# Feed-forward stage start: earlier weight pool and prefetch, fused operand preparation, a reordered first pair of Strassen column blocks, and a regrouped output projection

A Trainium2 kernel in Tile, reviewed for correctness before it was run.

## The reference

~~~python
import jax, jax.numpy as jnp
from jax import lax
import numpy as np
D_MODEL = 1024
BATCH = 1
SEQ = 1024
DEPTH = 2
N_A = DEPTH // 2
N_B = DEPTH - N_A
HEAD_DIM = 64
MEM_LEN = 256
N_MEM_HEADS = 4
MEM_WIDTH = N_MEM_HEADS * HEAD_DIM
MIX_WIDTH = D_MODEL - MEM_WIDTH
CONV_CH = MIX_WIDTH
CONV_WIDTH = 31
N_FOX_HEADS = MIX_WIDTH // HEAD_DIM
D_FF = 2816
FFN_CONV_WIDTH = 3
BLOCK_Q = 128
RMS_EPS = 1e-6
LN_EPS = 1e-5
kernel_name = "yoco_conformer_fox_hybrid"
def rmsnorm(x, g):
    xf = x.astype(jnp.float32)
    y = xf * lax.rsqrt(jnp.mean(xf * xf, axis=-1, keepdims=True) + RMS_EPS)
    return (y * g.astype(jnp.float32)).astype(x.dtype)
def layernorm(x, g, b):
    xf = x.astype(jnp.float32)
    mu = jnp.mean(xf, axis=-1, keepdims=True)
    var = jnp.mean(jnp.square(xf - mu), axis=-1, keepdims=True)
    y = (xf - mu) * lax.rsqrt(var + LN_EPS)
    return (y * g.astype(jnp.float32) + b.astype(jnp.float32)).astype(x.dtype)
def causal_dwconv(x, w, b):
    width, ch = w.shape
    y = lax.conv_general_dilated(
        x, w[:, None, :].astype(x.dtype), window_strides=(1,),
        padding=((width - 1, 0),), dimension_numbers=("NWC", "WIO", "NWC"),
        feature_group_count=ch)
    return y + b
def conformer_conv(u, b_glu, w_dw, b_dw, ln_g, ln_b):
    u = u + b_glu
    a, gate = jnp.split(u, 2, axis=-1)
    v = a * jax.nn.sigmoid(gate)
    v = causal_dwconv(v, w_dw, b_dw)
    v = layernorm(v, ln_g, ln_b)
    return jax.nn.silu(v)
def memory_attention(q, mem_k, mem_v):
    b, s, _ = q.shape
    qh = q.reshape(b, s, N_MEM_HEADS, HEAD_DIM)
    kh = mem_k.reshape(b, -1, N_MEM_HEADS, HEAD_DIM)
    vh = mem_v.reshape(b, -1, N_MEM_HEADS, HEAD_DIM)
    logits = jnp.einsum("bshd,bmhd->bhsm", qh, kh).astype(jnp.float32) * (HEAD_DIM ** -0.5)
    p = jax.nn.softmax(logits, axis=-1).astype(vh.dtype)
    o = jnp.einsum("bhsm,bmhd->bshd", p, vh)
    return o.reshape(b, s, MEM_WIDTH)
def forgetting_attention(q, k, v, cum_logf):
    b, s, h, dh = q.shape
    scale = dh ** -0.5
    outs = []
    for i in range(s // BLOCK_Q):
        q0 = i * BLOCK_Q
        kend = q0 + BLOCK_Q
        qb = q[:, q0:kend]
        kb = k[:, :kend]
        vb = v[:, :kend]
        logits = jnp.einsum("bqhd,bkhd->bhqk", qb, kb).astype(jnp.float32) * scale
        logits = logits + cum_logf[:, :, q0:kend, None] - cum_logf[:, :, None, :kend]
        qpos = q0 + jnp.arange(BLOCK_Q)
        kpos = jnp.arange(kend)
        logits = jnp.where(kpos[None, :] <= qpos[:, None], logits, -jnp.inf)
        p = jax.nn.softmax(logits, axis=-1).astype(vb.dtype)
        outs.append(jnp.einsum("bhqk,bkhd->bqhd", p, vb))
    return jnp.concatenate(outs, axis=1)
def conv_ffn(h, w_up, w_dw, b_dw, w_down):
    u = h @ w_up
    u = causal_dwconv(u, w_dw, b_dw)
    gate, val = jnp.split(u, 2, axis=-1)
    return (jax.nn.silu(gate) * val) @ w_down
def setup_inputs(seed: int = 0) -> dict:
    key = jax.random.key(seed)
    ks = jax.random.split(key, 24)
    f32 = jnp.float32
    nrm = lambda k, shape, scale: jax.random.normal(k, shape, f32) * scale
    gain = lambda k, shape: 1.0 + 0.05 * jax.random.normal(k, shape, f32)
    d = D_MODEL
    return {
        "x": jax.random.normal(ks[0], (BATCH, SEQ, d), f32),
        "mem": jax.random.normal(ks[1], (BATCH, MEM_LEN, d), f32),
        "g_mix": gain(ks[2], (DEPTH, d)),
        "w_in_a": nrm(ks[3], (N_A, d, 2 * CONV_CH + MEM_WIDTH), d ** -0.5),
        "b_glu": nrm(ks[4], (N_A, 2 * CONV_CH), 0.02),
        "w_dw_a": nrm(ks[5], (N_A, CONV_WIDTH, CONV_CH), CONV_WIDTH ** -0.5),
        "b_dw_a": nrm(ks[6], (N_A, CONV_CH), 0.02),
        "ln_g": gain(ks[7], (N_A, CONV_CH)),
        "ln_b": nrm(ks[8], (N_A, CONV_CH), 0.02),
        "g_kv": gain(ks[9], (d,)),
        "w_kvf": nrm(ks[10], (d, 2 * MIX_WIDTH + N_FOX_HEADS), d ** -0.5),
        "b_f": 2.0 + 0.5 * jax.random.normal(ks[11], (N_FOX_HEADS,), f32),
        "w_in_b": nrm(ks[12], (N_B, d, MIX_WIDTH + MEM_WIDTH), d ** -0.5),
        "g_mem": gain(ks[13], (d,)),
        "w_mem_kv": nrm(ks[14], (DEPTH, d, 2 * MEM_WIDTH), d ** -0.5),
        "w_out": nrm(ks[15], (DEPTH, d, d), d ** -0.5),
        "g_ffn": gain(ks[16], (DEPTH, d)),
        "w_up": nrm(ks[17], (DEPTH, d, 2 * D_FF), d ** -0.5),
        "w_dw_f": nrm(ks[18], (DEPTH, FFN_CONV_WIDTH, 2 * D_FF), FFN_CONV_WIDTH ** -0.5),
        "b_dw_f": nrm(ks[19], (DEPTH, 2 * D_FF), 0.02),
        "w_down": nrm(ks[20], (DEPTH, D_FF, d), D_FF ** -0.5),
        "g_final": gain(ks[21], (d,)),
    }
def reference(x, mem, g_mix, w_in_a, b_glu, w_dw_a, b_dw_a, ln_g, ln_b, g_kv, w_kvf, b_f,
              w_in_b, g_mem, w_mem_kv, w_out, g_ffn, w_up, w_dw_f, b_dw_f, w_down, g_final):
    bsz, seq, _ = x.shape
    mem_n = rmsnorm(mem, g_mem)
    k_sh = v_sh = cum_logf = None
    for l in range(DEPTH):
        h = rmsnorm(x, g_mix[l])
        mem_k, mem_v = jnp.split(mem_n @ w_mem_kv[l], 2, axis=-1)
        if l < N_A:
            p = h @ w_in_a[l]
            u, q_mem = p[..., :2 * CONV_CH], p[..., 2 * CONV_CH:]
            mix = conformer_conv(u, b_glu[l], w_dw_a[l], b_dw_a[l], ln_g[l], ln_b[l])
        else:
            if l == N_A:
                hk = rmsnorm(x, g_kv)
                kvf = hk @ w_kvf
                k_sh = kvf[..., :MIX_WIDTH].reshape(bsz, seq, N_FOX_HEADS, HEAD_DIM)
                v_sh = kvf[..., MIX_WIDTH:2 * MIX_WIDTH].reshape(bsz, seq, N_FOX_HEADS, HEAD_DIM)
                f_logit = (kvf[..., 2 * MIX_WIDTH:] + b_f).astype(jnp.float32)
                cum_logf = jnp.cumsum(jax.nn.log_sigmoid(f_logit), axis=1).transpose(0, 2, 1)
            p = h @ w_in_b[l - N_A]
            q, q_mem = p[..., :MIX_WIDTH], p[..., MIX_WIDTH:]
            q = q.reshape(bsz, seq, N_FOX_HEADS, HEAD_DIM)
            mix = forgetting_attention(q, k_sh, v_sh, cum_logf).reshape(bsz, seq, MIX_WIDTH)
        mem_o = memory_attention(q_mem, mem_k, mem_v)
        x = x + jnp.concatenate([mix, mem_o], axis=-1) @ w_out[l]
        x = x + conv_ffn(rmsnorm(x, g_ffn[l]), w_up[l], w_dw_f[l], b_dw_f[l], w_down[l])
    return rmsnorm(x, g_final)
_drawn_inputs = setup_inputs
def setup_inputs(seed=0):
    import zlib
    import numpy as np
    out = dict(_drawn_inputs(seed))
    spreads = {}
    factors = {'b_glu': 4.116,
     'ln_b': 4.655,
     'g_kv': 3.131,
     'g_mem': 8.0,
     'b_dw_f': 2.984,
     'b_dw_a': 4.19,
     'ln_g': 2.985}
    for name, (base, spread) in spreads.items():
        noise = np.random.default_rng([zlib.crc32(name.encode()), seed]).standard_normal(out[name].shape)
        drawn = base * np.exp(spread * noise) if base else spread * noise
        out[name] = __import__('jax').numpy.asarray(drawn.astype(out[name].dtype))
    for name, factor in factors.items():
        out[name] = (out[name] * factor).astype(out[name].dtype)
    return out
~~~

## The kernel before

This version passed the check below.

Parts that the change does not touch are left out, as marked.

~~~python
from contextlib import ExitStack, contextmanager
import numpy as np
import concourse.bass as bass
import concourse.tile as tile
from concourse import mybir
F32 = mybir.dt.float32
F32R = mybir.dt.float32r
BF16 = mybir.dt.bfloat16
AF = mybir.ActivationFunctionType
ALU = mybir.AluOpType
AX = mybir.AxisListType
P = 128
S = 1024
HS = 512
D = 1024
KD = D // P
DH = 64
MEM = 256
CONV = 768
CT = CONV // P
CW = 31
DFF = 2816
NF = DFF // P
FW = 3
NFOX = 12
NMH = 4
VP = 260
RMS_EPS = 1e-6
LN_EPS = 1e-5
SCALE = DH ** -0.5
NEG = -1e30
_VECS = [
# ... lines 33 to 37 left out
_VOFF = {}
# ... lines 39 to 42 left out
NVEC = _o
class Trunk:
# ... lines 45 to 54 left out
    def issue_after(self, ins):
        if ins is None:
            yield
        else:
            with self.tc.issue_after(ins):
                yield
    def vec(self, name, j=0, n=1):
        o = _VOFF[name] + j
        return self.vecs[:, o:o + n]
    def split(self, hi, lo, src, lo_eng=None, scale=None):
        nc = self.nc
        if scale is None:
# ... lines 67 to 71 left out
    def load_w(self, src, shape, gains=None, name="w", pools=None, lo_eng=None):
        nc = self.nc
        ph, pl = pools or ((self.main, "wh", None), (self.main, "wl", None))
        raw = self.main.tile([P] + shape, F32, tag="raw", name=f"{name}_raw", bufs=self.NRAW)
        nc.sync.dma_start(raw, src)
        hi = ph[0].tile([P] + shape, F32R, tag=ph[1], name=f"{name}_hi", bufs=ph[2])
        lo = pl[0].tile([P] + shape, F32R, tag=pl[1], name=f"{name}_lo", bufs=pl[2])
# ... lines 79 to 92 left out
    def nt(self, nm, w=HS):
        return self.main.tile([P, HS], F32, tag="nt", name=f"n{nm}")[:, :w]
    def bcast_row(self, col, nb, tag="b1"):
        nc = self.nc
        ps = self.ps.tile([P, nb * P], F32, tag=tag, name="bc") if isinstance(tag, str) else tag
# ... lines 98 to 101 left out
    def rstd_cols(self, acc, nb, n, eps, ps=None):
        nc = self.nc
        if ps is None:
            ps = self.ps.tile([P, nb], F32, tag="b1", name="st")
# ... lines 106 to 109 left out
    def rstd(self, ps, nb, n, eps):
        nc = self.nc
        sd = self.main.tile([P, 4], F32, tag="sd", name="sd")
        nc.scalar.activation(sd[:, :nb], ps, AF.Sqrt, bias=eps, scale=1.0 / n)
        r = self.main.tile([P, 4], F32, tag="rs", name="rs")
        nc.vector.reciprocal(r[:, :nb], sd[:, :nb])
        return r[:, :nb]
    def sum_squares(self, xs, w=HS, eng=None, tmp=None, two=None):
        nc = self.nc
        tmp = tmp or self.nt
# ... lines 120 to 130 left out
        return accs[0]
    def split_gain(self, hi, lo, x, gain):
        nc = self.nc
        if gain is None:
# ... lines 135 to 139 left out
    def htile(self, nm):
        return self.main.tile([P, HS], F32R, tag="h", name=nm)
    def normed(self, nm, gain, tmp1=None):
# ... lines 143 to 147 left out
        rb = self.main.tile([P, S], F32, tag="rb", name="rb")
# ... lines 149 to 158 left out
    def mem_k(self, mh, ml, rb, ks, wk):
        nc = self.nc
        ksh, ksl = ks
        for ct in range(2):
            wh, wl = wk[ct]
            ps = self.ps.tile([P, MEM], F32, tag="b1", name="mk")
# ... lines 165 to 173 left out
    def mem_v(self, mh, ml, rc, vs, wv):
        nc = self.nc
        for kb in range(2):
            ps = self.ps.tile([P, NMH, DH], F32, tag="b1", name="mv")
# ... lines 178 to 190 left out
    def mem_attention(self, qps, rb, ct, ks, vs, unit, half, put, tags, marks):
# ... lines 192 to 205 left out
        for e in range(2):
            hd = 2 * ct + e
            for hf in range(2):
                p = unit([P, 4, MEM], F32, "mp")
                nm = self.main.tile([P, 4], F32, tag="nm", name="nm")
                sm = self.main.tile([P, 4], F32, tag="sm", name="sm")
                for i2 in range(2):
                    ps = self.ps.tile([P, 2, MEM], F32, tag=tags[0], name="ms")
# ... lines 214 to 222 left out
                r = self.main.tile([P, 4], F32, tag="r", name="r")
# ... lines 224 to 226 left out
                po = self.ps.tile([P, HS], F32, tag=tags[2], name="mo")
                for kb in range(2):
                    pth = half(F32R, "mth")
                    ptl = half(F32R, "mtl")
                    pt = self.ps.tile([P, HS], F32, tag=tags[1], name="mt")
# ... lines 232 to 236 left out
                    nc.tensor.matmul(po, lhsT=vs[:, kb, hd], rhs=pth, start=kb == 0, stop=False)
                    mm = nc.tensor.matmul(po, lhsT=vs[:, kb, hd], rhs=ptl, start=False, stop=kb == 1)
                self.mark(mm, marks[4])
                put(e, hf, po)
# ... lines 241 to 243 left out
    def mark(self, mm, weight=1.0):
# ... lines 245 to 247 left out
        self.budget += self.rate * weight
        while self.budget >= 1 and self.fill:
            self.budget -= 1
            with self.issue_after(self.marks[-self.lag] if len(self.marks) >= self.lag else None):
                self.fill.pop(0)()
    def drain_fill(self, n=None):
        for _ in range(len(self.fill) if n is None else min(n, len(self.fill))):
            self.fill.pop(0)()
    def fold_rows(self, dst, po, e, tmp):
        nc = self.nc
# ... lines 258 to 262 left out
    def dup2(self, a, b):
        self.nc.sync.dma_start(a.bitcast(F32), b.bitcast(F32))
    def load_wo(self, l, m, n=KD):
        return self.load_w(self.wout[l, m, :, :n], [n, P], name=f"wo{l}{m}")
    def load_wm(self, l, u):
        return self.load_w(self.wout[l, 4 * u:4 * u + 4, :, CT:].rearrange("m p k c -> p m k c"), [4, KD - CT, P],
                           name=f"wm{l}{u}")
    def out_part(self, m, hf, w, mh, ml, order):
        wh, wl = w
        sl = slice(hf * HS, (hf + 1) * HS)
        ps = self.ps.tile([P, HS], F32, tag="b1", name="op")
        self.mm3(ps, [(wh[:, k], wl[:, k], mh[hf][k], ml[hf][k]) for k in order])
        self.nc.vector.tensor_tensor(self.x[m][:, sl], self.x[m][:, sl], ps, op=ALU.add)
    def chain(self, out, a, b, start):
        nc = self.nc
        ah, al = a
        bh, bl = b
        n = len(bh)
        for k in range(n):
            for j, (w, h) in enumerate(((ah, bh), (ah, bl), (al, bh))):
                mm = nc.tensor.matmul(out, lhsT=w[:, k], rhs=h[k], start=start and k == 0 and j == 0,
                                      stop=k == n - 1 and j == 2, skip_group_check=True)
        return mm
    def ffn_operands(self, l, fp, between):
        nc = self.nc
        K2 = KD // 2
        gain = f"g_ffn{l}"
        x = self.x
        h0, h1 = slice(0, HS), slice(HS, S)
        names = ("B11", "B21", "B22", "T1", "T2", "T3", "T4")
        ops = {n: ([None] * K2, [None] * K2) for n in names}
        def op(n, k):
            for i in range(2):
                if n in ("T1", "T2", "T3"):
                    t = fp.tile([P, HS], F32R, tag="h2", name=f"f{n}{i}{k}", bufs=6 * K2)
                else:
                    t = self.htile(f"f{n}{i}{k}")
                ops[n][i][k] = t
            return ops[n][0][k], ops[n][1][k]
        for n, o in (("B11", 0), ("B21", K2)):
            for k in range(K2):
                self.split_gain(*op(n, k), x[k + o][:, h0], self.vec(gain, k + o))
        for hf, sl in enumerate((h0, h1)):
            for k in range(KD):
                nc.sync.dma_start(self.d_x[:, k, sl], x[k][:, sl])
        accs = [self.sum_squares([x[k][:, sl] for k in range(KD)], two=5 if i else None)
                for i, sl in enumerate((h0, h1))]
        for k in range(K2):
            g, g2 = self.vec(gain, k), self.vec(gain, k + K2)
            x11, x12, x21, x22 = x[k][:, h0], x[k][:, h1], x[k + K2][:, h0], x[k + K2][:, h1]
            nc.scalar.activation(x11, x11, AF.Copy, scale=g)
            nc.vector.scalar_tensor_tensor(x12, x12, g, x11, op0=ALU.mult, op1=ALU.subtract)
            self.split_gain(*op("B22", k), x22, g2)
            nc.vector.scalar_tensor_tensor(x22, x22, g2, x12, op0=ALU.mult, op1=ALU.subtract)
            self.split(*op("T2", k), x22, lo_eng=nc.vector)
            self.split(*op("T1", k), x12)
            nc.gpsimd.tensor_tensor(x11, x22, x11, op=ALU.subtract)
            nc.vector.scalar_tensor_tensor(x21, x21, g2, x22, op0=ALU.mult, op1=ALU.subtract)
            self.split(*op("T3", k), x11)
            self.split(*op("T4", k), x21, lo_eng=nc.vector)
        between()
        return ops, accs
    def ffn(self, l):
        nc, tc = self.nc, self.tc
        K2 = KD // 2
        def unit(nm):
            return self.main.tile([P, S], F32, tag="x", name=f"f{nm}")
        with tc.tile_pool(name=f"up{l}", bufs=1) as fp:
            no = [0]
            def left(src):
                i, j = divmod(no[0], 2)
                no[0] += 1
                if j == 0:
                    if i % 4 < 3:
                        w = [self.main.tile([P, KD, P], F32R, tag=t, name=f"f{t}") for t in ("wh", "wl")]
                    else:
                        w = [fp.tile([P, KD, P], F32R, tag=t, name=f"f{t}") for t in ("wh2", "wl2")]
                    self.pair = w
                hi, lo = (w[:, j * K2:(j + 1) * K2] for w in self.pair)
                self.split(hi, lo, src)
                return hi, lo
            lo4, hi4 = slice(0, K2), slice(K2, KD)
            raws = {}
            def load(c):
                if c >= NF or c in raws:
                    return
                a = self.main.tile([P, KD, P], F32, tag="raw", name="wa", bufs=self.NRAW)
                b = fp.tile([P, KD, P], F32, tag="raw2", name="wb", bufs=2)
                nc.sync.dma_start(a, self.wup[l, c])
                nc.sync.dma_start(b, self.wup[l, c + NF])
                raws[c] = a, b
            st = {}
            def sums(c):
                a, b = raws[c]
                s12 = unit("s12").rearrange("p (k c) -> p k c", k=KD)
                s4 = self.nt("s4").rearrange("p (k c) -> p k c", k=K2)
                g = nc.gpsimd
                g.tensor_tensor(s12[:, lo4], b[:, lo4], b[:, hi4], op=ALU.add)
                g.tensor_tensor(s12[:, hi4], s12[:, lo4], a[:, lo4], op=ALU.subtract)
                g.tensor_tensor(b[:, lo4], a[:, lo4], b[:, lo4], op=ALU.subtract)
                g.tensor_tensor(s4, a[:, hi4], s12[:, hi4], op=ALU.subtract)
                st[c] = {"A": {"S1": s12[:, lo4], "S2": s12[:, hi4], "S3": b[:, lo4], "S4": s4,
                               "A11": a[:, lo4], "A12": a[:, hi4], "A22": b[:, hi4]}}
            load(0)
            ops, accs = self.ffn_operands(l, fp, lambda: (sums(0), load(1)))
            ybanks = self.ps.tile([P, 2, HS], F32, tag="b2b", name="uY")
            rb = self.main.tile([P, S], F32, tag="rb", name="rb")
            h0, h1 = slice(0, HS), slice(HS, S)
            def rstd_rows():
                ps = self.ps.tile([P, 2, HS], F32, tag="b2a", name="st")
                for hf in range(2):
                    sl = slice(hf * HS, (hf + 1) * HS)
                    r = self.rstd_cols(accs[hf], 4, D, self.eps_rms, ps[:, hf, :4])
                    nc.scalar.copy(rb[:, sl], self.bcast_row(r, 4, ps[:, hf]))
            def p(c, n, a, b, bank, start):
                d = st[c]
                if start:
                    d[bank] = (ybanks[:, c % 2] if bank == "Y" else
                               self.ps.tile([P, HS], F32, tag=f"c{2 * (bank == 'V') + c % 2}", name="u" + bank))
                self.chain(d[bank], left(d["A"][a]), ops[b], start)
                return d, d[bank]
            def p1(c):
                d = st[c]
                d["v"] = unit("uv")
                d["g"] = unit("ug")
                d, X = p(c, 1, "A11", "B11", "X", True)
                nc.scalar.copy(d["v"][:, h0], X)
            def p6(c):
                d, Y = p(c, 6, "S2", "T2", "Y", True)
                nc.vector.tensor_tensor(d["g"][:, h1], Y, d["v"][:, h0], op=ALU.add)
            def p5(c):
                d, V = p(c, 5, "S1", "T1", "V", True)
                nc.vector.tensor_tensor(d["v"][:, h1], V, d["v"][:, h0], op=ALU.add)
            def p2(c):
                d, X = p(c, 2, "A12", "B21", "X", False)
                if c == 0:
                    return
                nc.vector.tensor_tensor(d["g"][:, h0], X, rb[:, h0], op=ALU.mult)
                if c + 1 < NF:
                    sums(c + 1)
                    load(c + 2)
            def late2(c):
                d = st[c]
                nc.vector.tensor_tensor(d["g"][:, h0], d["X"], rb[:, h0], op=ALU.mult)
            def p7(c):
                d, Y = p(c, 7, "S3", "T3", "Y", False)
                nc.vector.tensor_tensor(d["v"][:, h1], Y, d["v"][:, h1], op=ALU.add)
                nc.vector.tensor_tensor(d["v"][:, h1], d["v"][:, h1], rb[:, h1], op=ALU.mult)
            def p3(c):
                d, V = p(c, 3, "S4", "B22", "V", False)
                nc.vector.tensor_tensor(V, V, d["g"][:, h1], op=ALU.add)
                nc.vector.tensor_tensor(d["g"][:, h1], V, rb[:, h1], op=ALU.mult)
                d["y"] = conv(c, 0)
            def p4(c):
                d, Y = p(c, 4, "A22", "T4", "Y", False)
                nc.vector.tensor_tensor(Y, Y, d["v"][:, h0], op=ALU.add)
                nc.vector.tensor_tensor(d["v"][:, h0], Y, rb[:, h0], op=ALU.mult)
                y = conv(c, 1)
                sg = d["y"]
                nc.vector.tensor_tensor(sg, sg, y, op=ALU.mult)
                nc.sync.dma_start(self.d_g[c], sg)
                del st[c]
            def conv(c, s):
                j = c + NF * s
                u = st[c]["gv"[s]]
                y = self.ps.tile([P, S], F32, tag="b2a", name="y")
                wd = f"w_dwf{l}"
                nc.scalar.activation(y, u, AF.Identity, bias=self.vec(f"b_dwf{l}", j), scale=self.vec(wd, FW * j + 2))
                nc.vector.scalar_tensor_tensor(y[:, 1:], u[:, :S - 1], self.vec(wd, FW * j + 1), y[:, 1:],
                                               op0=ALU.mult, op1=ALU.add)
                nc.vector.scalar_tensor_tensor(y[:, 2:], u[:, :S - 2], self.vec(wd, FW * j), y[:, 2:],
                                               op0=ALU.mult, op1=ALU.add)
                if s == 0:
# ... lines 436 to 439 left out
            p1(0)
            sums(1)
            load(2)
            p1(1)
            p2(0)
            X = st[1]["X"]
            self.chain(X, left(st[1]["A"]["A12"]), ops["B21"], False)
            rstd_rows()
            late2(0)
            late2(1)
            for f, c in ((p6, 0), (p5, 0), (p6, 1), (p7, 0), (p5, 1), (p3, 0), (p7, 1), (p4, 0), (p3, 1)):
                f(c)
                if f == p7 and c == 0:
                    sums(2)
                    load(3)
            for c in range(2, NF):
                for f, i in ((p1, 0), (p4, -1), (p6, 0), (p5, 0), (p2, 0), (p7, 0), (p3, 0)):
                    f(c + i)
            p4(NF - 1)
        with tc.tile_pool(name=f"dn{l}", bufs=1) as fp:
            self.ps.n, self.ps.ring = 0, ("c0", "c1", "c2", "c3", "b2a", "b2b")
            gs = {}
            G, N0 = 4, 3
            def prep(c):
                w = self.load_w(self.wdn[l, c], [D], name=f"wd{l}",
                                pools=None if c < N0 else ((fp, "dh", 7), (fp, "dl", 7)))
                g = self.main.tile([P, S], F32, tag="raw", name="g", bufs=self.NRAW)
                nc.sync.dma_start(g, self.d_g[c])
                hs = []
                for hf in range(2):
                    hi, lo = self.htile("gh"), self.htile("gl")
                    self.split(hi, lo, g[:, hf * HS:(hf + 1) * HS])
                    hs.append((hi, lo))
                gs[c] = (hs, w)
            def add_x(k, hf):
                xs = self.nt("xs")
                sl = slice(hf * HS, (hf + 1) * HS)
                nc.sync.dma_start(xs, self.d_x[:, k, sl])
                nc.vector.tensor_tensor(self.x[k][:, sl], self.x[k][:, sl], xs, op=ALU.add)
            def down_part(ts, m, hf, q=slice(0, HS), first=False):
                ps = self.ps.tile([P, HS], F32, tag="b1", name="dn")[:, :q.stop - q.start]
# ... lines 481 to 486 left out
            def down(cs):
                ts = [gs.pop(c) for c in cs]
                for hf in range(2):
                    for m in range(KD):
# ... lines 491 to 493 left out
            def down_final(cs):
                ts = [gs.pop(c) for c in cs]
                Q = 2 * P
                accs = fp.tile([P, 4, Q], F32, tag="y", name="facc", bufs=2)
                sqs = fp.tile([P, 4, Q], F32, tag="y", name="fsq", bufs=2)
                rows, queue = {}, []
                def scale(i, k):
                    sl = slice(i * Q, (i + 1) * Q)
                    nc.vector.scalar_tensor_tensor(self.x[k][:, sl], self.x[k][:, sl], self.vec("g_final", k), rows[i],
                                                   op0=ALU.mult, op1=ALU.mult)
                    nc.sync.dma_start(self.out[:, k, sl], self.x[k][:, sl])
                for i in range(4):
# ... lines 506 to 519 left out
                    tmp = self.ps.tile([P, 2, HS], F32, tag="b2", name="fin")
# ... lines 521 to 536 left out
    def layer_a(self):
        nc, tc = self.nc, self.tc
        stack = ExitStack()
        def unit(shape, dt, nm):
            return self.main.tile(shape, dt, tag="x", name=f"a{nm}")
        ws = {}
        def load(j):
            if j not in ws:
                ws[j] = self.load_w(self.wia[j], [KD, P], name=f"wia{j}")
            return ws[j]
        with tc.tile_pool(name="pm", bufs=1) as pm:
            mem = pm.tile([P, KD, MEM], F32, tag="mem", name="mem")
            mh = pm.tile([P, KD, MEM], F32R, tag="mh", name="mh")
            ml = pm.tile([P, KD, MEM], F32R, tag="ml", name="ml")
            def load2(src, n):
                w = src.shape[-1]
                raws = []
                for u in range(2):
                    raws.append(self.main.tile([P, n // 2, w], F32R, tag="h", name="mraw"))
                    nc.sync.dma_start(raws[u].bitcast(F32), src[:, u * n // 2:(u + 1) * n // 2])
                def split(pools):
                    hi, lo = (p[0].tile([P, n, w], F32R, tag=p[1], name="mw" + p[1], bufs=p[2]) for p in pools)
# ... lines 559 to 565 left out
            def ptmp(nm, w=HS):
                return pm.tile([P, HS], F32, tag="t", name=f"p{nm}", bufs=4)[:, :w]
            def mtmp(nm, w):
                return pm.tile([P, w], F32, tag="tm", name=f"m{nm}", bufs=3)
# ... lines 570 to 589 left out
            def normed(hf):
# ... lines 591 to 593 left out
                tmp = self.ps.tile([P, 2, HS], F32, tag="b2", name="xn")
# ... lines 595 to 608 left out
            mrb = pm.tile([P, MEM], F32, tag="mrb", name="mrb")
# ... lines 610 to 614 left out
            ks1 = tuple(pm.tile([P, NMH, MEM], F32R, tag=f"ks{i}", name=f"ks1{i}") for i in range(2))
            vs1 = pm.tile([P, 2, NMH, P], F32R, tag="vs", name="vs1")
# ... lines 617 to 620 left out
            vs0 = self.main.tile([P, 2, NMH, P], F32R, tag="rb", name="vs0")
# ... lines 622 to 630 left out
        pb = stack.enter_context(tc.tile_pool(name="pa2", bufs=1))
        vts = []
        for t in range(CT):
            v = pb.tile([P, CW - 1 + S], F32, tag="v", name=f"v{t}", bufs=CT)
            nc.gpsimd.memset(v[:, :CW - 1], 0.0)
            vts.append(v)
        wth = pb.tile([P, CT * CW], F32R, tag="wth", name="wth")
        wtl = pb.tile([P, CT * CW], F32R, tag="wtl", name="wtl")
# ... lines 639 to 643 left out
        def mtile(dt, nm):
            return pb.tile([P, HS], dt, tag="mt", name=nm, bufs=3)
        def conv_steps(t):
# ... lines 647 to 652 left out
            def start():
                d["vh"] = pb.tile([P, CW - 1 + S], F32R, tag="vh", name="vh")
                d["vl"] = pb.tile([P, CW - 1 + S], F32R, tag="vl", name="vl")
                self.split(d["vh"], d["vl"], v, lo_eng=nc.vector)
                with self.later(self.LATER):
                    y = d["y"] = pb.tile([P, 2, HS], F32, tag="yp", name="yp", bufs=2)
                    for hf in range(2):
                        nc.scalar.activation(y[:, hf], v[:, hf * HS + ne:hf * HS + ne + HS], AF.Identity,
                                             bias=self.vec("b_dwa", t), scale=w(ne))
                        for j in range(ne + 1, np_):
                            c = pb.tile([P, HS], F32, tag="ct", name="ct", bufs=2)
# ... lines 664 to 678 left out
            def tap(j, hfs):
                if j == 0 and hfs[0] == 0:
                    d["pe"] = self.ps.tile([P, 2, HS], F32, tag="b2", name="cpe")
                    d["g"] = {}
                if j not in d["g"]:
                    g = d["g"][j] = pb.tile([P, 2, P], F32R, tag="dg", name="dg", bufs=8)
# ... lines 685 to 708 left out
        def memattn(ct):
            w = load(2 * CT + ct)
            us = []
            for hf in range(2):
                us.append(self.ps.tile([P, HS], F32, tag=f"c{2 + hf}", name="uq"))
# ... lines 714 to 719 left out
        def glu_steps(t):
            sgs = []
            d = {}
            def step(i):
# ... lines 724 to 729 left out
                if kk == 0:
                    d["u"] = self.ps.tile([P, HS], F32, tag=f"c{hf}", name="ua" if val else "ug")
                half(ws[j], d["u"], hf, [2 * kk, 2 * kk + 1])
                if kk == 3:
# ... lines 734 to 739 left out
                    else:
                        sg = pb.tile([P, HS], F32, tag="sg", name="sg", bufs=2)
# ... lines 742 to 757 left out
        self.drain_fill()
        mxh, mxl = [[None] * KD, [None] * KD], [[None] * KD, [None] * KD]
        def mx(hf, k):
            mxh[hf][k] = self.htile(f"mxh{hf}{k}")
            mxl[hf][k] = self.htile(f"mxl{hf}{k}")
            return mxh[hf][k], mxl[hf][k]
        for ct in range(2):
            for hf in range(2):
                self.split(*mx(hf, CT + ct), outs[ct][:, hf * HS:(hf + 1) * HS])
        wm = [self.load_wm(0, u) for u in range(2)]
        for k in range(KD):
            self.x[k] = self.main.tile([P, S], F32, tag="x", name=f"x1{k}")
            nc.sync.dma_start(self.x[k], self.xT[:, k])
        def mem_step(m, hf):
            wh, wl = wm[m // 4]
            ps = self.ps.tile([P, HS], F32, tag=f"c{2 + m % 2}", name="om")
            sl = slice(hf * HS, (hf + 1) * HS)
            self.mm3(ps, [(wh[:, m % 4, j], wl[:, m % 4, j], mxh[hf][CT + j], mxl[hf][CT + j]) for j in range(2)])
            nc.vector.tensor_tensor(self.x[m][:, sl], self.x[m][:, sl], ps, op=ALU.add)
        stats = self.ps.tile([P, 2, HS], F32, tag="b2", name="lst")
        def lnorm(hf):
            sl = slice(hf * HS, (hf + 1) * HS)
            ys = [vts[t][:, sl] for t in range(CT)]
            mb = self.ps.tile([P, HS], F32, tag=f"c{hf}", name="mean")
# ... lines 782 to 784 left out
            self.mark(mm)
            st = stats[:, hf, :4]
            for t in range(CT):
                nc.vector.tensor_tensor(ys[t], ys[t], mb, op=ALU.subtract)
                sq = self.nt("lsq")
                nc.scalar.activation(sq, ys[t], AF.Square)
                for j in range(4):
                    mm = nc.tensor.matmul(st[:, j:j + 1], lhsT=sq[:, j * P:(j + 1) * P], rhs=self.ones1,
                                          start=t == 0 and j == 0, stop=t == CT - 1 and j == 3)
                self.mark(mm)
            r = self.rstd(st, 4, CONV, self.eps_ln)
            rb_ = self.bcast_row(r, 4, f"c{hf}")
            self.mark(self.last_bc)
            for t in range(CT):
                nc.vector.tensor_tensor(ys[t], ys[t], rb_, op=ALU.mult)
                nc.scalar.activation(ys[t], ys[t], AF.Silu, bias=self.vec("ln_b", t), scale=self.vec("ln_g", t))
                self.split(*mx(hf, t), ys[t], lo_eng=nc.gpsimd if t % 2 else nc.vector)
        self.set_fill([lambda m=m, hf=hf: mem_step(m, hf) for hf in range(2) for m in range(KD)], self.MRATE, self.MLAG)
        lnorm(0)
        lnorm(1)
        self.drain_fill()
        for hf in range(2):
            for m in (0, 4, 1, 5, 2, 6, 3, 7):
                self.out_part(m, hf, self.load_wo(0, m, CT), mxh, mxl, range(CT))
        stack.close()
    def layer_b(self):
        nc, tc = self.nc, self.tc
        stack = ExitStack()
        pc = stack.enter_context(tc.tile_pool(name="pc", bufs=1))
        self.ps.ring = ("c2", "c3")
        def pth(dt, nm):
            return pc.tile([P, HS], dt, tag="pt", name=nm, bufs=6)
        wqm = self.load_w(self.wib[CT], [KD, P], gains=self.vec("g_mix1", 0, KD), name="wqm0")
        xh, xl, rb, cols = self.normed("b", None, tmp1=lambda nm, w: pth(F32, nm))
        self.ps.ring = ("c0", "c1", "c2", "c3")
        for k in range(KD):
            nc.sync.dma_start(self.d_x[:, k], self.x[k])
        def unit(shape, dt, nm):
            return self.main.tile(shape, dt, tag="x", name=f"b{nm}")
        def ptile(w=HS):
            return pc.tile([P, HS], F32, tag="ps", name="ps", bufs=4)[:, :w]
# ... lines 826 to 835 left out
        def memattn(ct):
            w = wqm if ct == 0 else self.load_w(self.wib[CT + ct], [KD, P], gains=self.vec("g_mix1", 0, KD),
                                                name=f"wqm{ct}")
            hs = []
            for hf in range(2):
                u = self.ps.tile([P, HS], F32, tag=f"c{hf}", name="pq")
# ... lines 842 to 844 left out
            def put(e, hf, po):
                self.fold_rows(o[hf], po, e, self.nt("fr"))
                if e == 1:
                    nc.sync.dma_start(self.d_mix[CT + ct, :, hf * HS:(hf + 1) * HS], o[hf])
            self.mem_attention(hs, rb, ct, ks1, vs1, unit, pth, put, ("b2", "c2", "c3"), self.VMARKS)
        fl = pc.tile([P, KD, NFOX], F32, tag="fl", name="fl")
        pv = ExitStack()
        vp = pv.enter_context(tc.tile_pool(name="pv", bufs=1))
        wv = {}
        def load_v(pc_):
            if pc_ < 3 and pc_ not in wv:
                wv[pc_] = [self.load_w(self.wv[pc_, u], [4, VP], gains=self.vec("g_kv", 4 * u, 4), name=f"wv{pc_}{u}",
                                       pools=((vp, "vh", 4), (vp, "vl", 4))) for u in range(2)]
        def v_steps(pc_):
            d = {}
            def step(i):
# ... lines 861 to 864 left out
                if kk == 0:
                    d["ps"] = self.ps.tile([P, VP], F32, tag=f"c{t % 2}", name="vps")
# ... lines 867 to 873 left out
                if kk == 3:
                    r = cols[hf][:, ti:ti + 1]
                    vo = vp.tile([P, 4, P], F32R, tag="vo", name="vo", bufs=3)
# ... lines 877 to 891 left out
        pb = stack.enter_context(tc.tile_pool(name="pb", bufs=1))
        st = []
        for e in range(2):
            d = {n: pb.tile([P, S], F32R, tag=f"{n}{e}", name=f"{n}{e}") for n in ("q1", "q2", "k1", "k2")}
# ... lines 896 to 901 left out
        kqv, ws = {}, {}
        def load(u):
            t, n = u // 2, "kq"[u % 2]
            if t < CT and (t, n) not in ws:
# ... lines 906 to 908 left out
        def kq_steps(t):
            d = kqv[t] = {}
            def step(i):
# ... lines 912 to 917 left out
                if k == 0:
                    d["u"] = self.ps.tile([P, HS], F32, tag="c1" if t == 0 and hf else "c0", name="pq")
# ... lines 920 to 931 left out
        sc = [pc.tile([P, N96], F32, tag=f"s{i}", name=f"sc{i}") for i in range(4)]
# ... lines 933 to 945 left out
        for hf in range(2):
            pl = self.ps.tile([NFOX, HS], F32, tag="b1", name="lft")
# ... lines 948 to 966 left out
        def prep(t, e):
# ... lines 968 to 980 left out
            vs = pb.tile([P, KD, P], F32R, tag="vsf", name="vsf", bufs=2)
            nc.sync.dma_start(vs.bitcast(F32), self.d_v[h // 4, :, h % 4])
            return vs
        def scores(e, i):
            d = st[e]
            kr = slice(0, DH + 4) if e == 0 else slice(0, P)
            L = P * (i + 1)
# ... lines 988 to 991 left out
            ps = self.ps.tile([P, 2, HS], F32, tag="b2", name="fs")
# ... lines 993 to 1001 left out
            nm = self.main.tile([P, 4], F32, tag="nm", name="nm")[:, 0:1]
# ... lines 1003 to 1005 left out
            sm = self.main.tile([P, 4], F32, tag="sm", name="sm")[:, 0:1]
            nc.scalar.activation(po, src, AF.Exp, bias=nm, accum_out=sm)
            r = self.main.tile([P, 4], F32, tag="r", name="r")[:, 0:1]
# ... lines 1009 to 1015 left out
        ftring = [self.ps.tile([P, 2, 2 * P], F32, tag=f"c{i}", name="ft") for i in (1, 2)]
        foring = self.ps.tile([P, 2, 2 * P], F32, tag="c3", name="fo")
        def values(e, I, p0, p1, vs, o):
            po = foring[:, I % 2]
            for jj in range(I + 1):
# ... lines 1021 to 1043 left out
        def finish(it):
            (t, e, I), p0, p1 = it
            o = pc.tile([P, 2 * P], F32, tag="mix", name="mix", bufs=3)
# ... lines 1047 to 1056 left out
        EARLY = self.EARLY
        mxh, mxl = [[None] * KD, [None] * KD], [[None] * KD, [None] * KD]
        wos = {}
        def load_mix(k):
            src = self.main.tile([P, S], F32, tag="raw", name="mr", bufs=self.NRAW)
# ... lines 1062 to 1067 left out
        def load_x(k):
            self.x[k] = self.main.tile([P, S], F32, tag="x", name=f"x2{k}")
            nc.sync.dma_start(self.x[k], self.d_x[:, k])
        def out_loads():
            wos[0] = self.load_wo(1, 0)
            for k in (6, 7, 0):
                load_mix(k)
            for k in range(EARLY):
                load_x(k)
            for k in (1, 2, 3):
                load_mix(k)
            for m in range(1, EARLY):
                wos[m] = self.load_wo(1, m)
        def out_steps():
            ks = [6, 7, 0, 1, 2, 3]
            d = {}
            def step(m, hf, j):
                k = ks[j]
                sl = slice(hf * HS, (hf + 1) * HS)
                wh, wl = wos[m]
                if j == 0:
                    d["u"] = self.ps.tile([P, HS], F32, tag="c0", name="op")
                self.mm3(d["u"], [(wh[:, k], wl[:, k], mxh[hf][k], mxl[hf][k])], start=j == 0, stop=j == len(ks) - 1)
                if j == len(ks) - 1:
                    nc.vector.tensor_tensor(self.x[m][:, sl], self.x[m][:, sl], d["u"], op=ALU.add)
            return [lambda m=m, hf=hf, j=j: step(m, hf, j) for m in range(EARLY) for hf in range(2)
                    for j in range(len(ks))]
        for n, (t, e, I) in enumerate(its):
            i = n % 8
            if n == self.OLOAD:
# ... lines 1098 to 1103 left out
            p0 = scores(e, 2 * I)
            p1 = scores(e, 2 * I + 1)
            pend.append(((t, e, I), p0, p1))
            if len(pend) > self.LOOK:
                finish(pend.pop(0))
            if t + 1 < CT:
                if i == self.PREP[0]:
# ... lines 1111 to 1116 left out
        wos[EARLY] = self.load_wo(1, EARLY)
        self.ps.n = 0
        for k in range(EARLY, KD):
            load_x(k)
        order = [6, 7, 0, 1, 2, 3, 4, 5]
        for m in range(EARLY, KD - 2):
            w = wos.get(m) or self.load_wo(1, m)
            for hf in range(2):
                self.out_part(m, hf, w, mxh, mxl, order)
            if m == EARLY:
                for m0 in range(EARLY):
                    for hf in range(2):
                        self.out_part(m0, hf, wos[m0], mxh, mxl, order[-2:])
        ws = [self.load_wo(1, m) for m in (KD - 2, KD - 1)]
        for hf in range(2):
            for j, m in enumerate((KD - 2, KD - 1)):
                self.out_part(m, hf, ws[j], mxh, mxl, order)
        stack.close()
    NRAW = 2
    EARLY = 2
    OLOAD = 40
    OFILL = 40
    VMARKS = (1.1, 1.0, 1.1, 0.7, 0)
    VFIRST = 0
    FMARKS = (1.0, 0.0, 1.0)
    ORD = (8, 8, 12, 8, 4, 12)
    MARKS = (0.7, 1.5, 0.7, 1.2, 0.5)
    MRATE = 2
    MLAG = 3
    ALO = [(0, 3), (0, 4), (0, 6), (1, 1), (1, 3), (1, 4)]
    TWO = 5
    WEARLY = 0
    FLAG = 15
    FDVE = 4
    G = 2
    NPE = (6, 5, 5, 5, 6, 8)
    AHEAD = 20
    ORATE = 0.9
    NPOOL = (9, 9, 6, 10, 9, 13)
    ARATE = 3.5
    ALAG = 3
    AFIRST = 8
    LATER = 100
    LAG = 2
    VLAG = 3
    VRATE = 3.0
    GENG = staticmethod(lambda nc: nc.gpsimd)
    LOENG = staticmethod(lambda nc: nc.vector)
    RATE = 0.8888888888888888
    LOOK = 1
    PREP = (5, 7)
    NORMACT = (1, 3)
    def run(self):
        nc, tc, ctx = self.nc, self.tc, self.ctx
        cp = ctx.enter_context(tc.tile_pool(name="const", bufs=1))
        self.ps = ctx.enter_context(tc.tile_pool(name="ps", bufs=2, space=bass.MemoryType.PSUM))
        dr = ctx.enter_context(tc.tile_pool(name="dr", bufs=1, space=bass.MemoryType.DRAM))
        self.vecs = cp.tile([P, NVEC], F32, name="vecs")
        nc.scalar.dma_start(self.vecs, self.vecs_d)
        self.ident = cp.tile([P, P], F32, name="ident")
        self.bf = cp.tile([P, NFOX], F32, name="bf")
        self.identb = cp.tile([P, P], BF16, name="identb")
        self.maskb = cp.tile([P, P], BF16, name="maskb")
        self.ones1 = cp.tile([P, 1], F32, name="ones1")
        nc.vector.memset(self.ones1, 1.0)
        warm = cp.tile([P, 1], F32, name="warm")
        nc.scalar.copy(warm, self.ones1)
        self.inv_conv = cp.tile([P, 1], F32, name="inv_conv")
        nc.vector.memset(self.inv_conv, 1.0 / CONV)
        self.eps_rms = cp.tile([P, 1], F32, name="eps_rms")
        nc.vector.memset(self.eps_rms, RMS_EPS)
        self.eps_ln = cp.tile([P, 1], F32, name="eps_ln")
        nc.vector.memset(self.eps_ln, LN_EPS)
        self.d_x = dr.tile([P, KD, S], F32, name="d_x")
        self.d_ks = [dr.tile([P, NMH, MEM], F32, name=f"d_ks{i}") for i in range(2)]
        self.d_vs = dr.tile([P, 2, NMH, P], F32, name="d_vs")
        self.d_v = dr.tile([3, P, 4, KD, P], F32, name="d_v")
        self.d_c = dr.tile([NFOX, 4, S], F32, name="d_c")
        self.d_mix = dr.tile([KD, P, S], F32, name="d_mix")
        self.d_g = dr.tile([NF, P, S], F32, name="d_g")
        main = self.main_pool = ctx.enter_context(tc.tile_pool(name="main", bufs=1))
        class M:
            BUFS = {"x": KD, "h": 4 * KD, "wh": 3, "wl": 3, "nt": 3, "rb": 1, "sd": 2, "rs": 4, "nm": 4, "sm": 4,
                    "r": 4}
            @staticmethod
            def tile(shape, dt, tag, name, bufs=None):
                return main.tile(shape, dt, tag=tag, name=name, bufs=bufs or M.BUFS[tag])
        self.main = M
        class PS:
            ring, n, m = ("c0", "c1", "c2", "c3"), 0, 0
            @staticmethod
            def tile(shape, dt, tag, name):
# ... lines 1209 to 1214 left out
                return ps_pool.tile(shape, dt, tag=tag, name=name, bufs=1)
        ps_pool = self.ps
        self.ps = PS
        self.x = [self.main.tile([P, S], F32, tag="x", name=f"x{k}") for k in range(KD)]
# ... lines 1219 to 1222 left out
_SHAPES = {
# ... lines 1224 to 1265 left out
def build(nc, T=Trunk):
    aps = {n: nc.dram_tensor(f"in_{n}", s, F32, kind="ExternalInput").ap() for n, s in _SHAPES.items()}
    aps["out"] = nc.dram_tensor("out_y", (P, KD, S), F32, kind="ExternalOutput").ap()
# ... lines 1269 to 1281 left out
~~~

## The change

The change starts each feed-forward stage sooner after the attention output projection. The attention pools close early so that the `up` pool can open and prefetch two weight blocks. In layer A the projection finishes output blocks in the order 0, 4, 1, 5, … so that each pair of x tiles can be stored, squared and turned into Strassen operands at once. Products for the first two column blocks are then issued in the order in which their operands appear, with the RMS factor applied later.

~~~diff
--- before.py
+++ after.py
@@ -282,59 +282,75 @@
             for j, (w, h) in enumerate(((ah, bh), (ah, bl), (al, bh))):
                 mm = nc.tensor.matmul(out, lhsT=w[:, k], rhs=h[k], start=start and k == 0 and j == 0,
                                       stop=k == n - 1 and j == 2, skip_group_check=True)
         return mm
-    def ffn_operands(self, l, fp, between):
+    def ffn_begin(self, l):
+        self.fstack = ExitStack()
+        fp = self.fp = self.fstack.enter_context(self.tc.tile_pool(name=f"up{l}", bufs=1))
+        self.wbs = {}
+        for c in range(2):
+            self.load_b(l, c)
+    def load_b(self, l, c):
+        b = self.wbs[c] = self.fp.tile([P, KD, P], F32, tag="raw2", name="wb", bufs=2)
+        self.nc.sync.dma_start(b, self.wup[l, c + NF])
+    def ffn_operands(self, l):
         nc = self.nc
         K2 = KD // 2
         gain = f"g_ffn{l}"
         x = self.x
         h0, h1 = slice(0, HS), slice(HS, S)
         names = ("B11", "B21", "B22", "T1", "T2", "T3", "T4")
         ops = {n: ([None] * K2, [None] * K2) for n in names}
+        for n in names:
+            for k in range(K2):
+                for i in range(2):
+                    if n in ("T1", "T2", "T3"):
+                        t = self.fp.tile([P, HS], F32R, tag="h2", name=f"f{n}{i}{k}", bufs=6 * K2)
+                    else:
+                        t = self.htile(f"f{n}{i}{k}")
+                    ops[n][i][k] = t
         def op(n, k):
-            for i in range(2):
-                if n in ("T1", "T2", "T3"):
-                    t = fp.tile([P, HS], F32R, tag="h2", name=f"f{n}{i}{k}", bufs=6 * K2)
-                else:
-                    t = self.htile(f"f{n}{i}{k}")
-                ops[n][i][k] = t
             return ops[n][0][k], ops[n][1][k]
-        for n, o in (("B11", 0), ("B21", K2)):
-            for k in range(K2):
-                self.split_gain(*op(n, k), x[k + o][:, h0], self.vec(gain, k + o))
-        for hf, sl in enumerate((h0, h1)):
-            for k in range(KD):
-                nc.sync.dma_start(self.d_x[:, k, sl], x[k][:, sl])
-        accs = [self.sum_squares([x[k][:, sl] for k in range(KD)], two=5 if i else None)
-                for i, sl in enumerate((h0, h1))]
+        acc = self.main.tile([P, S], F32, tag="rb", name="sacc")
+        v = nc.vector
         for k in range(K2):
+            for q in (k, k + K2):
+                for sl in (h0, h1):
+                    nc.sync.dma_start(self.d_x[:, q, sl], x[q][:, sl])
+                    if q == 0:
+                        nc.scalar.activation(acc[:, sl], x[q][:, sl], AF.Square)
+                    else:
+                        sq = self.nt("sq")
+                        nc.scalar.activation(sq, x[q][:, sl], AF.Square)
+                        nc.gpsimd.tensor_tensor(acc[:, sl], acc[:, sl], sq, op=ALU.add)
             g, g2 = self.vec(gain, k), self.vec(gain, k + K2)
             x11, x12, x21, x22 = x[k][:, h0], x[k][:, h1], x[k + K2][:, h0], x[k + K2][:, h1]
+            self.split_gain(*op("B11", k), x11, g)
             nc.scalar.activation(x11, x11, AF.Copy, scale=g)
-            nc.vector.scalar_tensor_tensor(x12, x12, g, x11, op0=ALU.mult, op1=ALU.subtract)
+            v.scalar_tensor_tensor(x12, x12, g, x11, op0=ALU.mult, op1=ALU.subtract)
+            self.split(*op("T1", k), x12, lo_eng=v)
+            self.split_gain(*op("B21", k), x21, g2)
             self.split_gain(*op("B22", k), x22, g2)
-            nc.vector.scalar_tensor_tensor(x22, x22, g2, x12, op0=ALU.mult, op1=ALU.subtract)
-            self.split(*op("T2", k), x22, lo_eng=nc.vector)
-            self.split(*op("T1", k), x12)
-            nc.gpsimd.tensor_tensor(x11, x22, x11, op=ALU.subtract)
-            nc.vector.scalar_tensor_tensor(x21, x21, g2, x22, op0=ALU.mult, op1=ALU.subtract)
-            self.split(*op("T3", k), x11)
-            self.split(*op("T4", k), x21, lo_eng=nc.vector)
-        between()
-        return ops, accs
+            v.scalar_tensor_tensor(x22, x22, g2, x12, op0=ALU.mult, op1=ALU.subtract)
+            self.split(*op("T2", k), x22, lo_eng=v)
+            v.tensor_tensor(x11, x22, x11, op=ALU.subtract)
+            self.split(*op("T3", k), x11, lo_eng=v)
+            v.scalar_tensor_tensor(x21, x21, g2, x22, op0=ALU.mult, op1=ALU.subtract)
+            self.split(*op("T4", k), x21, lo_eng=v)
+        return ops, acc
     def ffn(self, l):
         nc, tc = self.nc, self.tc
         K2 = KD // 2
         def unit(nm):
             return self.main.tile([P, S], F32, tag="x", name=f"f{nm}")
-        with tc.tile_pool(name=f"up{l}", bufs=1) as fp:
+        with self.fstack:
+            fp = self.fp
             no = [0]
             def left(src):
                 i, j = divmod(no[0], 2)
                 no[0] += 1
                 if j == 0:
-                    if i % 4 < 3:
+                    if i % 4:
                         w = [self.main.tile([P, KD, P], F32R, tag=t, name=f"f{t}") for t in ("wh", "wl")]
                     else:
                         w = [fp.tile([P, KD, P], F32R, tag=t, name=f"f{t}") for t in ("wh2", "wl2")]
                     self.pair = w
@@ -343,15 +359,15 @@
                 return hi, lo
             lo4, hi4 = slice(0, K2), slice(K2, KD)
             raws = {}
             def load(c):
-                if c >= NF or c in raws:
+                if c >= NF:
                     return
                 a = self.main.tile([P, KD, P], F32, tag="raw", name="wa", bufs=self.NRAW)
-                b = fp.tile([P, KD, P], F32, tag="raw2", name="wb", bufs=2)
                 nc.sync.dma_start(a, self.wup[l, c])
-                nc.sync.dma_start(b, self.wup[l, c + NF])
-                raws[c] = a, b
+                if c > 1:
+                    self.load_b(l, c)
+                raws[c] = a, self.wbs.pop(c)
             st = {}
             def sums(c):
                 a, b = raws[c]
                 s12 = unit("s12").rearrange("p (k c) -> p k c", k=KD)
@@ -363,17 +379,20 @@
                 g.tensor_tensor(s4, a[:, hi4], s12[:, hi4], op=ALU.subtract)
                 st[c] = {"A": {"S1": s12[:, lo4], "S2": s12[:, hi4], "S3": b[:, lo4], "S4": s4,
                                "A11": a[:, lo4], "A12": a[:, hi4], "A22": b[:, hi4]}}
             load(0)
-            ops, accs = self.ffn_operands(l, fp, lambda: (sums(0), load(1)))
+            load(1)
+            ops, acc = self.ffn_operands(l)
+            sums(0)
+            sums(1)
             ybanks = self.ps.tile([P, 2, HS], F32, tag="b2b", name="uY")
             rb = self.main.tile([P, S], F32, tag="rb", name="rb")
             h0, h1 = slice(0, HS), slice(HS, S)
             def rstd_rows():
                 ps = self.ps.tile([P, 2, HS], F32, tag="b2a", name="st")
                 for hf in range(2):
                     sl = slice(hf * HS, (hf + 1) * HS)
-                    r = self.rstd_cols(accs[hf], 4, D, self.eps_rms, ps[:, hf, :4])
+                    r = self.rstd_cols(acc[:, sl], 4, D, self.eps_rms, ps[:, hf, :4])
                     nc.scalar.copy(rb[:, sl], self.bcast_row(r, 4, ps[:, hf]))
             def p(c, n, a, b, bank, start):
                 d = st[c]
                 if start:
@@ -394,9 +413,9 @@
                 d, V = p(c, 5, "S1", "T1", "V", True)
                 nc.vector.tensor_tensor(d["v"][:, h1], V, d["v"][:, h0], op=ALU.add)
             def p2(c):
                 d, X = p(c, 2, "A12", "B21", "X", False)
-                if c == 0:
+                if c < 2:
                     return
                 nc.vector.tensor_tensor(d["g"][:, h0], X, rb[:, h0], op=ALU.mult)
                 if c + 1 < NF:
                     sums(c + 1)
@@ -409,8 +428,13 @@
                 nc.vector.tensor_tensor(d["v"][:, h1], Y, d["v"][:, h1], op=ALU.add)
                 nc.vector.tensor_tensor(d["v"][:, h1], d["v"][:, h1], rb[:, h1], op=ALU.mult)
             def p3(c):
                 d, V = p(c, 3, "S4", "B22", "V", False)
+                if c > 1:
+                    late3(c)
+            def late3(c):
+                d = st[c]
+                V = d["V"]
                 nc.vector.tensor_tensor(V, V, d["g"][:, h1], op=ALU.add)
                 nc.vector.tensor_tensor(d["g"][:, h1], V, rb[:, h1], op=ALU.mult)
                 d["y"] = conv(c, 0)
             def p4(c):
@@ -436,23 +460,25 @@
                     sg = unit("sg")
                     nc.scalar.activation(sg, y, AF.Silu)
                     return sg
                 return y
-            p1(0)
-            sums(1)
+            for f in (p1, p5, p2, p3):
+                f(0)
+                f(1)
+                if f == p2:
+                    rstd_rows()
+                    late2(0)
+                    late2(1)
+            p6(0)
+            late3(0)
+            p6(1)
+            late3(1)
             load(2)
-            p1(1)
-            p2(0)
-            X = st[1]["X"]
-            self.chain(X, left(st[1]["A"]["A12"]), ops["B21"], False)
-            rstd_rows()
-            late2(0)
-            late2(1)
-            for f, c in ((p6, 0), (p5, 0), (p6, 1), (p7, 0), (p5, 1), (p3, 0), (p7, 1), (p4, 0), (p3, 1)):
-                f(c)
-                if f == p7 and c == 0:
-                    sums(2)
-                    load(3)
+            sums(2)
+            load(3)
+            p7(0)
+            p7(1)
+            p4(0)
             for c in range(2, NF):
                 for f, i in ((p1, 0), (p4, -1), (p6, 0), (p5, 0), (p2, 0), (p7, 0), (p3, 0)):
                     f(c + i)
             p4(NF - 1)
@@ -802,12 +828,14 @@
         self.set_fill([lambda m=m, hf=hf: mem_step(m, hf) for hf in range(2) for m in range(KD)], self.MRATE, self.MLAG)
         lnorm(0)
         lnorm(1)
         self.drain_fill()
-        for hf in range(2):
-            for m in (0, 4, 1, 5, 2, 6, 3, 7):
-                self.out_part(m, hf, self.load_wo(0, m, CT), mxh, mxl, range(CT))
         stack.close()
+        self.ffn_begin(0)
+        for m in (0, 4, 1, 5, 2, 6, 3, 7):
+            w = self.load_wo(0, m, CT)
+            for hf in range(2):
+                self.out_part(m, hf, w, mxh, mxl, range(CT))
     def layer_b(self):
         nc, tc = self.nc, self.tc
         stack = ExitStack()
         pc = stack.enter_context(tc.tile_pool(name="pc", bufs=1))
@@ -1113,26 +1141,23 @@
                     vss[t + 1, 1] = prep(t + 1, 1)
         for it in pend:
             finish(it)
         self.drain_fill()
-        wos[EARLY] = self.load_wo(1, EARLY)
+        stack.close()
+        self.ffn_begin(1)
+        ms = [m for m in (2, 4, 5, 6, 3, 7)]
         self.ps.n = 0
-        for k in range(EARLY, KD):
+        for k in ms:
             load_x(k)
         order = [6, 7, 0, 1, 2, 3, 4, 5]
-        for m in range(EARLY, KD - 2):
-            w = wos.get(m) or self.load_wo(1, m)
+        for m in ms:
+            w = self.load_wo(1, m)
             for hf in range(2):
                 self.out_part(m, hf, w, mxh, mxl, order)
             if m == EARLY:
                 for m0 in range(EARLY):
                     for hf in range(2):
                         self.out_part(m0, hf, wos[m0], mxh, mxl, order[-2:])
-        ws = [self.load_wo(1, m) for m in (KD - 2, KD - 1)]
-        for hf in range(2):
-            for j, m in enumerate((KD - 2, KD - 1)):
-                self.out_part(m, hf, ws[j], mxh, mxl, order)
-        stack.close()
     NRAW = 2
     EARLY = 2
     OLOAD = 40
     OFILL = 40
~~~

## The check

The check is the build for the chip, then a run in the instruction-level simulator with its race detector on. The run must end, and the outputs must be finite and agree with the reference within bounds. The ways it can end:

A. it passes
B. a data race: two accesses to the same memory (SBUF, PSUM or DRAM) that nothing orders, a PSUM bank conflict among them
C. a semaphore race: a wait that different increments can meet, or an increment or clear that is not ordered with a wait and can change what the wait sees
D. deadlock or hang: instructions wait on each other for ever, whether the build finds the cycle, the simulator stops, or the run times out
E. NaN or inf turns up in an output or on the way
F. wrong values: finite, but they differ from the reference by more than the check allows
G. a read of memory that was never written or still holds another tile's data, or an access out of bounds
H. the build refuses the kernel: no space, an operand or instruction that the hardware rules do not allow, or a check of the builder such as low-precision accumulation
I. the chip stops the program with an error

## The review, before the run

**Least trusted: `acc` and `rb` share one slot.** `acc` has `tag="rb", name="sacc"`, and `rb` has the same tag with one buffer.
- In `rstd_rows`, `nc.scalar.copy(rb[:, sl], ...)` for half 0 is the first write of `rb`. In code order it precedes the read of `acc[:, h1]`.
- The slot goes over at the first write and only after every access to `acc`, so that copy must wait for the half 1 statistics matmuls.
- Those matmuls run on TensorE, read a finished `acc` and write `ps[:, 1, :4]`, which is another bank than half 0 uses. They need nothing from the waiting copy, so there is no cycle.
- The passing version relied on the same freedom: its `load(2)` came before `p2(0)` read `a` of block 0, with two `raw` slots.

**Second: `raw2`, two slots.**
- `load(2)` needs block 0's `b`, last read by `left` in `p7(0)` and `p4(0)`. `sums(2)`, which needs the new `b`, stands before both in the code.
- Those splits write pairs 5 and 6 of the `wh`/`wl` rotation. These slots were last held by pairs 1 (`p5`) and 2 (`p2`), which are finished.
- The splits need no later `x` or `nt` tile, so they run first and release `b`. The old order also had `sums(2)` before `p4(0)`.
- `load(3)` waits for `p4(1)` in the first loop trip. `sums(3)` comes after it.

**`x` slots, eight.** First writes go `s12_0, s12_1, uv0, uv1, ug0, ug1, sg0, sg1`, which is exactly eight once ffn_operands releases the x tiles. `s12_2` takes `s12_0`'s slot after the splits in `p5(0)` and `p6(0)`. `uv2` takes `s12_1`'s or `ug0`'s.

**`h` and `h2`.** B11, B21, B22 and T4 make 32 `h` tiles for 32 slots. T1 to T3 make 24 for `bufs=6 * K2`. Creating them all up front does no harm, since slots are given at first write. The `mx` tiles leave `h` after the last `out_part`, which depends on none of the new tiles.

**`nt`.** `s4_0` and `s4_1` hold two of three slots. `s4_2` comes after `p3(0)` and `p3(1)`.

**PSUM.** X uses c0/c1, V uses c2/c3, Y uses b2b, and statistics and conv use b2a: eight banks. Each accumulation owns its bank: p1 then p2 in X, p5 then p3 in V, p6, p7, p4 in Y. No other `start` clears those bits in between. conv's `y` frees b2a through `sg` before the next one.

**Algebra.**
- In each k, the d_x stores and both Square reads precede any overwrite of x[k] or x[k+4].
- `x12` becomes T1, `x22` T2 = B22−T1, `x11` T3 = T2−B11, and `x21` T4 = B21−T2. Each is split before its source changes.
- `late3` adds P5+P3 to P1+P6. It runs after `p6` has filled `g[:, h1]` and `late2` has filled `g[:, h0]`. `p7` and `p4` still find P1+P5 and P1 in `v`.
- `acc` starts from Square at q = 0 and adds seven more, all fp32, before the ones matmul.

**Loop counts.** `p2` returns early for c < 2. `load(2)`, `sums(2)` and `load(3)` are explicit, and the loop then does `sums(c + 1)` and `load(c + 2)` from c = 2. Every block is loaded once, and `wbs.pop` finds each entry.

**Pools.** `stack.close()` now precedes `out_part`, which visibly uses main-pool weights and x, PSUM and the `mx` lists. Layer B's `load_mix` body is not shown, but `mx` is `htile` in layer A. The `up` pool has the same tags and sizes as before, opened after the same close, so space is unchanged.

**Layer B projection.** `wos[0]`, `wos[1]` and m = 2 fill three `wh` slots. The `m == EARLY` branch consumes the first two before m = 4 loads. All eight x tiles are loaded and finished.

**Engines.** The new GpSimd add touches SBUF only. VectorE takes at most one PSUM input.

Chances: A 0.87, B 0.01, C 0.005, D 0.05, E 0.005, F 0.02, G 0.01, H 0.02, I 0.01.

Forecast: A

## The result

The version deadlocked.

~~~text
DeadlockException: Deadlock detected!
Tile wa_4056 (needed by I-4057, InstDMACopy from kernel.py::366) is waiting for a slot of tag 'raw' of pool 'main' (bufs=2); all of that tag's slots are held by wa_3888, wa_3898.
Tile rb_3678 (needed by I-3794, InstTensorCopy from kernel.py::395) is waiting for a slot of tag 'rb' (without tag= or offset=, a tile's tag is its name) of pool 'main' (bufs=1); all of that tag's slots are held by sacc_3528.
Tile wb_4058 (needed by I-4059, InstDMACopy from kernel.py::294) is waiting for a slot of tag 'raw2' of pool 'up0' (bufs=2); all of that tag's slots are held by wb_3890, wb_3900.
Tile uX_3962 (needed by I-3965, InstMatmult from kernel.py::283) is waiting for a slot of tag 'c0' of pool 'ps' (bufs=1); all of that tag's slots are held by uX_3681.
If the tiles on a line above must be live at the same time, raise bufs= for their tag or give some of them another tag.
  line 1301, in kernel: build(nc)
  line 1294, in build: with tile.TileContext(nc, schedule_with_timeline_sim=True) as tc:
~~~

## The repair

A later version passed the same check. Against the failing version:

~~~diff
--- before.py
+++ after.py
@@ -383,22 +383,22 @@
             load(1)
             ops, acc = self.ffn_operands(l)
             sums(0)
             sums(1)
             ybanks = self.ps.tile([P, 2, HS], F32, tag="b2b", name="uY")
             rb = self.main.tile([P, S], F32, tag="rb", name="rb")
             h0, h1 = slice(0, HS), slice(HS, S)
             def rstd_rows():
                 ps = self.ps.tile([P, 2, HS], F32, tag="b2a", name="st")
-                for hf in range(2):
-                    sl = slice(hf * HS, (hf + 1) * HS)
-                    r = self.rstd_cols(acc[:, sl], 4, D, self.eps_rms, ps[:, hf, :4])
-                    nc.scalar.copy(rb[:, sl], self.bcast_row(r, 4, ps[:, hf]))
+                rs = [self.rstd_cols(acc[:, hf * HS:(hf + 1) * HS], 4, D, self.eps_rms, ps[:, hf, :4])
+                      for hf in range(2)]
+                for hf, r in enumerate(rs):
+                    nc.scalar.copy(rb[:, hf * HS:(hf + 1) * HS], self.bcast_row(r, 4, ps[:, hf]))
             def p(c, n, a, b, bank, start):
                 d = st[c]
                 if start:
                     d[bank] = (ybanks[:, c % 2] if bank == "Y" else
                                self.ps.tile([P, HS], F32, tag=f"c{2 * (bank == 'V') + c % 2}", name="u" + bank))
                 self.chain(d[bank], left(d["A"][a]), ops[b], start)
                 return d, d[bank]
             def p1(c):
                 d = st[c]
~~~

## Why

The accumulator for the sum of squares was put into the tag `rb`: `acc = self.main.tile([P, S], F32, tag="rb", name="sacc")`. The RMS rows `rb` use the same tag, and `BUFS` gives `"rb": 1`. So the first write of `rb` can be placed only after every access to `acc` has been placed.

`rstd_rows` breaks that order. Per half, it calls `rstd_cols(acc[:, sl], ...)` and then does `nc.scalar.copy(rb[:, sl], ...)`. In code order:

1. the statistics of half 0 read `acc[:, h0]`;
2. the copy for half 0 makes the first write of `rb`;
3. the statistics of half 1 read `acc[:, h1]`.

Step 2 waits for the slot, and the slot's holder cannot be released until step 3 has been placed. The tool states the wait: `rb_3678` is "needed by I-3794, InstTensorCopy from kernel.py::395". Counting lines from the repair's hunk header, line 395 is that copy, and the holder is `sacc_3528`.

In the earlier version the accumulators came from `sum_squares`, which is called without `tmp` and so uses `self.nt`. The copy did not wait on the accumulator.

The other lines of the message follow from this one:

- `rb_3678` is followed by `uv`, `ug` and `uX`, which makes `uX_3681` the X tile of `p1(0)`. Its last reader is `late2(0)`, which needs `rb`, so `c0` is never released.
- X uses `c0` for even blocks, so `uX_3962` belongs to `p1(2)`, the start of the first loop trip.
- `wa_3888` and `wa_3898` are ten numbers apart. That is `load(2)` (two tiles, two DMAs) plus `sums(2)` (two tiles, four operations), so they are `load(2)` and `load(3)`. `wa_4056` and `wb_4058` are then `load(4)` in `p2(2)`, stuck behind the stalled block 2.

One thing is open: why the half 1 matmuls were not placed ahead of the copy, since other later work was. `wb_3890` and `wb_3900` hold both `raw2` slots, so the splits of `p4(1)` had already been placed. They need a third `wh` slot while the pair shared by `p4(0)` and `p1(2)` is still held. That slot can come only from `p3` or `p7`, whose matmuls are coded after `rstd_rows`.

TensorE was therefore not simply held in code order. A possible link is the single PSUM tile `ps`, which both halves write and the copy reads. The message does not show this, and the bodies of `rstd_cols` and `bcast_row` are left out.

The repair calls `rstd_cols` for both halves first, in the list `rs`, and only then does the two broadcasts and copies. Every read of `acc` now precedes the first write of `rb`, so the slot can pass on in code order. This cures the cycle rather than hiding it, although the two tiles still share one slot. Keeping both `r` tiles alive is affordable, since `"rs": 4`. The rest of the hunk is unchanged context. Giving `acc` a slot of its own should also break the cycle, at the cost of space (not run).

## On a chip

The build raised the exception while scheduling, so no program for the chip came out of it. Nothing shown says how such a schedule would behave on hardware; this rests on the tool message alone.

## The review in hindsight

The review put the right place first and described the wait exactly, then closed it with: "They need nothing from the waiting copy, so there is no cycle." This assumed that the half 1 matmuls would be placed ahead of a copy that precedes them in code. Part of the ground given was that they write "another bank than half 0 uses". Nothing printed establishes that two halves of one tile are independent for the scheduler, and both halves do go through the one tile `ps`.

The precedent was weak too. "The passing version relied on the same freedom" cites `raw` tiles with two slots and unrelated readers. There the reader shares no tile with the waiting write.

The printed code was enough to distrust the place before any run. `"rb": 1`, `tag="rb", name="sacc"`, and a loop body that reads one half and then writes the other tile show a reader of the old tile coded after the first write of the new one. The case rested on reordering alone, yet D was given only 0.05. The message contradicts none of the other slot counts in the review, and its remaining lines are consequences of this wait.

## What to carry to other kernels

When a change moves a tile into a tag with one buffer, list every access to the old tile and check that all of them stand before the first write of the new one in code order, or that each later one waits for nothing behind that write. A loop over halves that reads the old tile and writes the new one in the same body fails the code-order part of this test at the first half. Do not count on the scheduler to lift the later reads; here the build deadlocked. Split the loop so that all reads come first, as the passing repair did.
